# A change to a kernel

A Trainium2 kernel in Tile. Each change is traced through the code before it is run; then its result is given, and at the end why.

## The inputs

From the reference program:

~~~python
D_MODEL = 1024
BATCH = 1
SEQ = 2048
DEPTH = 1
DEC_BATCH = 8
DEC_SEQ = 16
PAST_LEN = 2048
CHUNK = 64
D_A = 1024
D_B = 1024
GMLP_CHUNK = 128
A_GROUPS = 8
A_GROUP_DIM = D_A // A_GROUPS
CONV_WIDTH = 31
CONV_HIST = CONV_WIDTH - 1
EPS = 1e-6
SPLITS = (D_A, 2 * D_A, 3 * D_A, 3 * D_A + D_B, 3 * D_A + 2 * D_B, 3 * D_A + 3 * D_B, 3 * D_A + 3 * D_B + D_MODEL)
IN_COLS = 3 * D_A + 3 * D_B + 2 * D_MODEL
kernel_name = 'streaming_gmlp_conformer_hybrid'
_first_inputs = setup_inputs
_narrow_inputs = setup_inputs
~~~

The reference program's inputs, by name, type and shape:

~~~text
x_prompt: float32 [1, 2048, 1024]
x_sample: float32 [8, 16, 1024]
state_conv: float32 [1, 8, 30, 1024]
c_prompt: float32 [1, 1024]
c_sample: float32 [8, 1024]
w_ada: float32 [1, 1024, 3072]
b_ada: float32 [1, 3072]
norm_g: float32 [1, 1024]
w_in: float32 [1, 1024, 8192]
b_in: float32 [1, 8192]
ln_v_g: float32 [1, 1024]
ln_v_b: float32 [1, 1024]
w_spatial: float32 [1, 8, 128, 128]
b_spatial: float32 [1, 8, 128]
conv_w: float32 [1, 31, 1024]
conv_b: float32 [1, 1024]
ln_c_g: float32 [1, 1024]
ln_c_b: float32 [1, 1024]
w_o_a: float32 [1, 1024, 1024]
w_o_b: float32 [1, 1024, 1024]
w_out: float32 [1, 1024, 1024]
final_g: float32 [1024]
~~~

## The kernel

This version passes the check below. Parts that the changes do not touch are left out, as marked.

~~~python
import heapq
from contextlib import ExitStack
import concourse.bass as bass
import concourse.tile as tile
from concourse import mybir
from concourse._compat import with_exitstack
from concourse.masks import make_identity
F32 = mybir.dt.float32
F32R = mybir.dt.float32r
AF = mybir.ActivationFunctionType
ALU = mybir.AluOpType
PSUM = bass.MemoryType.PSUM
P = 128
D = 1024
KC = D // P
NS = 8
LS = 16
SAMPLE = NS * LS
SEQ = 2048
TAPS = 31
HIST = TAPS - 1
EPS = 1e-6
SW = HIST + LS
UW = 800
NSLOT = 47
NRAW = 5
NUNIT = 9
ADA = [(-3, False, False), (-0.5, True, True), (0.5, False, True), (1.5, False, False)]
XD = -6
# ... lines 30 to 38 stand in the diff
GROUPS = [(0, 768, 0), (0, 768, 768), (SAMPLE, 512, 1536)]
VC = 256
class Val:
    def __init__(self, plan, tag, shape, dt, name):
        self.plan, self.tag, self.shape, self.dt, self.name = plan, tag, shape, dt, name
        self.t = None
        self.uses = 0
        self.free_at = 0.0
        self.parts = {}
    def __getitem__(self, key):
        return self.t[key]
    def part(self, key):
        if key not in self.parts:
            self.parts[key] = Part(self)
        return self.parts[key]
# ... lines 54 to 58 left out
class Op:
    __slots__ = ("eng", "cost", "fn", "vals", "due", "nb", "step", "func", "n_deps", "users",
                 "ready", "seq", "lat")
class Plan:
# ... lines 63 to 77 left out
    def op(self, eng, cost, fn, reads=(), writes=(), due=0.0, nb=-1, step=None, func=None,
           commute=False, lat=0.0):
        o = Op()
        o.eng, o.cost, o.fn, o.due, o.nb, o.step, o.func = eng, cost, fn, due, nb, step, func
        o.lat = lat
        o.users, o.ready, o.seq = [], 0.0, len(self.ops)
        deps = set()
        vals = set()
        for x in reads:
            p = x if isinstance(x, Part) else x.part(None)
            vals.add(p.val)
            deps.update(p.writers)
            p.readers.append(o)
        for x in writes:
            p = x if isinstance(x, Part) else x.part(None)
            vals.add(p.val)
            if commute and p.commuting and not p.readers:
                p.writers.append(o)
                continue
            deps.update(p.readers)
            deps.update(p.writers)
            p.writers, p.readers, p.commuting = [o], [], commute
        deps.discard(o)
        for d in deps:
            d.users.append(o)
        o.n_deps = len(deps)
        o.vals = list(vals)
        for v in vals:
            v.uses += 1
        self.ops.append(o)
        return o
    def run(self):
# ... lines 110 to 122 left out
        at = 0
# ... lines 124 to 207 left out
def c_dve(n):
    return n / 960.0 + 0.13
def c_dve2(n):
    return n / 1920.0 + 0.13
def c_act(n, fixed=0.15):
    return n / 1200.0 + fixed
# ... lines 214 to 216 left out
def encoder_kernel(ctx: ExitStack, tc: tile.TileContext, xT, hist0, cT, w_ada, w_cols, w_v,
# ... lines 218 to 228 left out
    stp = ctx.enter_context(tc.tile_pool(name="st", bufs=2, space=PSUM))
# ... lines 230 to 242 left out
    def kd(shape, name):
        v = plan.val(None, shape, F32, name)
        v.t = drp.tile(shape, F32, name=name)
        v.uses = 1 << 30
        return v
    uid = [0]
    def slot(name, dt=F32):
        uid[0] += 1
        return plan.val("u", [P, UW], dt, f"{name}_{uid[0]}")
# ... lines 252 to 268 left out
    vec = kv([P, 15 * 8 + 24], "vec")
# ... lines 270 to 276 left out
    V_NORM, V_BIN, V_LVG, V_LVB, V_CB, V_LCG, V_LCB, V_FG, V_ADA = 0, 8, 72, 80, 88, 96, 104, 112, 120
    def col(base, j):
        return vec.t[:, base + j:base + j + 1]
    def dma(out_fn, in_ap, writes, nbytes, due=0.0, nb=-1, reads=(), extra=0.0):
        return op("sp", nbytes / 340e3 + extra, lambda: nc.sync.dma_start(out=out_fn(), in_=in_ap),
                  writes=writes, reads=reads, due=due, nb=nb, lat=2.0)
# ... lines 283 to 285 left out
    step_no = [0]
# ... lines 287 to 293 left out
       reads=[vec], writes=[vec], due=-9)
    op("pool", 0.5, lambda: make_identity(nc, ident.t), writes=[ident])
    op("dve", 0.1, lambda: nc.vector.tensor_tensor(fold.t, ident.t[:, :9], ident.t[:, 9:18], op=ALU.add),
       reads=[ident], writes=[fold], due=-9)
    op("pool", 0.3, lambda: nc.gpsimd.memset(ones.t, 1.0), writes=[ones])
    op("act", 0.3, lambda: nc.scalar.activation(ones_r.t, ones.t, AF.Copy), reads=[ones], writes=[ones_r],
       due=-6)
    op("pool", 0.2, lambda: nc.gpsimd.memset(half.t, -0.5), writes=[half])
    op("act", 0.3, lambda: nc.scalar.activation(cin.t, cin.t, AF.Silu), reads=[cin], writes=[cin],
       due=-9, func="silu")
# ... lines 304 to 312 left out
    def halved(src, src_ap, hi, hi_ap, lo, lo_ap, n, due):
        op("act", c_act(n, 0.1), lambda: nc.scalar.activation(hi_ap(), src_ap(), AF.Copy),
           reads=[src], writes=[hi], due=due)
        op("dve", c_dve(n), lambda: nc.vector.tensor_tensor(
            lo_ap(), src_ap(), hi_ap().bitcast(F32), op=ALU.subtract),
           reads=[src, hi], writes=[lo], due=due + 0.1)
    def weight(src, shape, due, name):
# ... lines 320 to 323 left out
        dma(lambda: view(wr), src, [wr], n * P * 4, due=due - 2)
        halved(wr, lambda: wr.t[:, :n], wh, lambda: wh.t[:, :n], wl, lambda: wl.t[:, :n], n, due - 0.8)
        return wh, wl, view
    HB = D // 2
    kept = {}
    def weight_pair(wi, gi, due):
        us = [unit(f"w{i}") for i in range(7)]
        if wi in kept:
            store_ = kept[wi]
            for i, u in enumerate(us):
                op("sp", D * 512 / 340e3, lambda i=i, u=u: nc.sync.dma_start(
# ... lines 335 to 337 left out
        r1, r2, ss = raw("ra"), raw("rb"), raw("rs")
        for r, i in ((r1, wi), (r2, wi + 1)):
            dma(lambda r=r: r.t, w_cols[i], [r], D * 512, due=due - 3)
        def tt(o, oh, a, ah, b, bh, sign, d):
            op("dve", c_dve(HB), lambda: nc.vector.tensor_tensor(
                o.t[:, oh * HB:oh * HB + HB], a.t[:, ah * HB:ah * HB + HB], b.t[:, bh * HB:bh * HB + HB],
                op=ALU.add if sign > 0 else ALU.subtract), reads=[a, b], writes=[o], due=d)
        d = due - 1.3
        halved(r1, lambda: r1.t, us[0], lambda: us[0].t, us[1], lambda: us[1].t, D, d)
        tt(ss, 1, r2, 0, r2, 1, 1, d)
        tt(ss, 0, ss, 1, r1, 0, -1, d + 0.1)
        halved(ss, lambda: ss.t, us[2], lambda: us[2].t, us[3], lambda: us[3].t, D, d + 0.3)
        tt(r2, 0, r1, 0, r2, 0, -1, d + 0.4)
# ... lines 351 to 361 stand in the diff
        for i, u in enumerate(us):
            op("sp", D * 512 / 340e3, lambda i=i, u=u: nc.sync.dma_start(
                out=store_.t[:, i, :], in_=u.t.bitcast(F32)), reads=[u], writes=[store_.part(i)],
               due=due + 0.25 * i, lat=2.0)
        return us
    AW = 256
    def ada(name, q, at, due, whole):
        ps = bank(f"ada{name}{q}")
# ... lines 370 to 376 stand in the diff
                        nc.tensor.matmul(ps.t[:9, :AW], cin.t[:, k, :], w.t[:, z * AW:(z + 1) * AW],
                                         start=(k == 0), stop=(k == KC - 1))
                op("pe", len(ks) * 0.43, mm4, reads=[w, cin], writes=[ps], due=due)
                continue
            wh, wl = slot("wah", F32R), slot("wal", F32R)
            op("act", c_act(m, 0.1), lambda w=w, wh=wh, m=m: nc.scalar.activation(
                wh.t[:, :m], w.t[:, :m], AF.Copy), reads=[w], writes=[wh], due=due)
            op("dve", c_dve(m), lambda w=w, wh=wh, wl=wl, m=m: nc.vector.tensor_tensor(
                wl.t[:, :m], w.t[:, :m], wh.t[:, :m].bitcast(F32), op=ALU.subtract),
               reads=[w, wh], writes=[wl], due=due)
            def mm(wh=wh, wl=wl, ks=ks):
                for z, k in enumerate(ks):
                    for i, x in enumerate((wh, wl)):
                        nc.tensor.matmul(ps.t[:18, :AW], cr.t[:, k, :], x.t[:, z * AW:(z + 1) * AW],
                                         start=(k == 0 and i == 0), stop=(k == KC - 1 and i == 1))
            op("pe", len(ks) * 0.22, mm, reads=[wh, wl, cr], writes=[ps], due=due)
        a = slot("ada")
        rows = 9 if whole else 18
        op("act", 0.35, lambda: nc.scalar.activation(a.t[:rows, :AW], ps.t[:rows, :AW], AF.Copy),
           reads=[ps], writes=[a], due=due)
        def tr():
            for i in range(2):
                nc.tensor.matmul(ps.t[:, AW + 9 * i:AW + 9 * i + 9], a.t[:rows, i * P:(i + 1) * P], fold.t[:rows, :],
# ... lines 400 to 402 left out
        for i in range(2):
            j = 2 * q + i
            if name == "scale":
                op("dve", 0.2, lambda i=i, j=j: nc.vector.tensor_scalar(
                    dst.t[:, j, :], ps.t[:, AW + 9 * i:AW + 9 * i + 9], col(V_ADA + 8, j), col(V_NORM, j),
                    op0=ALU.add, op1=ALU.mult), reads=[ps, vec], writes=[dst.part(j)], due=due)
            else:
                base = V_ADA + (0 if name == "shift" else 16)
                op("dve", 0.15, lambda i=i, j=j: nc.vector.tensor_scalar(
                    dst.t[:, j, :], ps.t[:, AW + 9 * i:AW + 9 * i + 9], col(base, j), None, op0=ALU.add),
# ... lines 413 to 421 left out
    def rstd(ps, nt, due, name, scale=1.0 / D):
# ... lines 423 to 430 left out
    def over_partitions(hi, lo, cuts, due, name, scale=1.0):
# ... lines 432 to 442 left out
    def spread(r, nt, cuts, due, name, direct=False):
# ... lines 444 to 468 left out
    def both(v):
        return [v.part(0), v.part(1)]
    def split(src, n, due, name):
        hi, lo = slot(f"{name}h", F32R), slot(f"{name}l", F32R)
# ... lines 473 to 478 left out
    def product(wi, acts, cuts, name):
        st = new_step()
        wh, wl, _ = weight(w_cols[wi].rearrange("p (k c) -> p k c", k=KC), (KC, P), st, name)
        ps = pair(name)
        state = {"n": 0}
        for k in range(KC):
            hi, lo = acts[k][:2]
            reads = acts[k][2] if len(acts[k]) > 2 else [hi, lo]
            def mm(k=k, hi=hi, lo=lo):
                first, last = state["n"] == 0, state["n"] == KC - 1
                state["n"] += 1
                ks = slice(k * P, (k + 1) * P)
                for i, (a, b) in enumerate(((wh, hi), (wh, lo), (wl, hi))):
                    for z, (c0, cw_) in enumerate(cuts):
                        nc.tensor.matmul(ps.t[:, z, :cw_], a.t[:, ks], b.t[:, c0:c0 + cw_],
                                         start=first and i == 0, stop=last and i == 2)
            op("pe", 3 * len(cuts) * c_mm(cuts[0][1]), mm, reads=[wh, wl, *reads], writes=[ps], due=st + k * 0.1,
               step=st, commute=True)
        return ps, st
    def p2(v, nh):
        return v.t[:, :2 * nh].rearrange("p (a b) -> p a b", a=2)
    def halves(n):
        return [(0, n // 2), (n // 2, n // 2)]
    def strassen(wi, bias, gi, hx, n, name, func=None, table=None, off=0):
        nh = n // 2
        st = new_step()
        st2 = new_step()
        x1h, x1l, x2h, x2l, x3h, x3l, x4 = weight_pair(wi, gi, st)
# ... lines 507 to 511 left out
        def prod(wn, xn, acc, part, first, step, due):
            wh, wl, ho, lo_ = W[wn]
            xs = [hx[xn, k] for k in range(4)]
            def mm():
                for k in range(4):
                    hi, lo, xo, _ = xs[k]
                    for i, (a, o, b) in enumerate(((wh, ho, hi), (wh, ho, lo), (wl, lo_, hi))):
                        nc.tensor.matmul(acc(), a.t[:, o + k * P:o + (k + 1) * P], b.t[:, xo:xo + nh],
                                         start=first and k == 0 and i == 0, stop=k == 3 and i == 2,
                                         skip_group_check=True)
            op("pe", 12 * c_mm(nh), mm, reads=[wh, wl] + [p for x in xs for p in x[3]], writes=[part],
               due=due, step=step)
        out = [slot(f"{name}{i}") for i in range(2)]
        def half(i, z):
            return out[i].t[:, off + z * nh:off + z * nh + nh]
        def snap(i, z, due, f=AF.Identity, t=None):
            op("act", c_act(nh, 0.28), lambda: nc.scalar.activation(half(i, z), B(), f, bias=col(bias, i)),
               reads=[bk, vec], writes=[out[i].part(z)], due=due, func=t)
# ... lines 530 to 537 left out
        op("dve", c_dve(nh), lambda: nc.vector.tensor_tensor(half(1, 1), C(), half(1, 1), op=ALU.add),
           reads=[pc, out[1].part(1)], writes=[out[1].part(1)], due=st - 2)
        prod("A22", "T4", B, bk, False, st2, st2 + 0.5)
        prod("S4", "B22", C, pc, False, st2, st2 + 0.6)
        op("dve", c_dve(n), lambda: nc.vector.tensor_tensor(
            out[0].t[:, off:off + n].rearrange("p (a b) -> p a b", a=2), ac.t[:, :, :nh],
            out[0].t[:, off:off + n].rearrange("p (a b) -> p a b", a=2), op=ALU.add),
           reads=[pa, pc, *both(out[0])], writes=both(out[0]), due=st2 + 1)
        snap(1, 0, st2 + 1, func or AF.Identity, table)
        if func:
            op("act", c_act(nh), lambda: nc.scalar.activation(half(1, 1), half(1, 1), func),
               reads=[out[1].part(1)], writes=[out[1].part(1)], due=st2 + 1, func=table)
            op("act", c_act(n), lambda: nc.scalar.activation(
# ... lines 551 to 557 stand in the diff
           reads=parts_ or [v], writes=[a], due=due, lat=2.0)
    def get(x, j, n, due, nb):
        a, v = away[x, j], slot(f"{x}b")
        op("sp", n * 512 / 340e3, lambda: nc.sync.dma_start(out=v.t[:, :n], in_=a.t[:, :n]),
           reads=[a], writes=[v], due=due, nb=nb, lat=2.0)
        return v
    def segments(gi, b0, bn):
        ns, npr, p0 = GROUPS[gi]
        out = []
        if b0 < ns:
            out.append((0, b0, min(bn, ns - b0)))
        if b0 + bn > ns:
            a = max(b0, ns)
            out.append((a - b0, SAMPLE + p0 + a - ns, b0 + bn - a))
        return out
    def load_x(k, gi, b0, bn, due, nb):
        x = slot(f"x{k}")
        def go():
            for o, c, m in segments(gi, b0, bn):
                nc.sync.dma_start(out=x.t[:, o:o + m], in_=xT[k * P:(k + 1) * P, c:c + m])
        op("sp", bn * 512 / 340e3, go, writes=[x], due=due, nb=nb, lat=2.0)
        return x
    class H:
        def __init__(self, ns, n):
            self.n, self.nh = n, n // 2
            self.hi = [slot(f"h{k}h", F32R) for k in range(KC)]
            self.lo = [slot(f"h{k}l", F32R) for k in range(KC)]
            self.first = ["s", "pa"] if ns else ["pa"]
        def parts(self, k, halves_=(0, 1)):
            keys = (self.first if 0 in halves_ else []) + (["pb"] if 1 in halves_ else [])
            return [v.part(x) for v in (self.hi[k], self.lo[k]) for x in keys]
    def prepare(gi, due, nb, dr=None):
        ns, npr, _ = GROUPS[gi]
# ... lines 591 to 606 left out
        for k in range(KC):
            x = xs[k]
            dk = due + k * 0.1 if nb >= 0 else ADA[k // 2][0] + 0.05
            hi, lo = h.hi[k], h.lo[k]
# ... lines 611 to 638 left out
    def combined(h, due):
        n, nh = h.n, h.nh
        out, later = {}, []
        h3 = [[slot(f"t3{x}", F32R) for x in "hl"] for _ in range(2)]
        def two(o, oo, a, ao, b, bo, d):
            op("dve", c_dve(nh), lambda: nc.vector.tensor_tensor(
                o.t[:, oo:oo + nh], a.t[:, ao:ao + nh], b.t[:, bo:bo + nh], op=ALU.subtract),
               reads=[a, b], writes=[o], due=d)
        def parted(x, xo, m, hi, lo, o, hw, lw, d):
            op("act", c_act(m, 0.1), lambda: nc.scalar.activation(
                hi.t[:, o:o + m], x.t[:, xo:xo + m], AF.Copy), reads=[x], writes=[hw], due=d)
            op("dve", c_dve(m), lambda: nc.vector.tensor_tensor(
                lo.t[:, o:o + m], x.t[:, xo:xo + m], hi.t[:, o:o + m].bitcast(F32), op=ALU.subtract),
               reads=[x, hw], writes=[lw], due=d + 0.05)
        for k in range(4):
            d = due + k
            xa, xb = slot(f"ta{k}"), slot(f"tb{k}")
            for x, kk in ((xa, k), (xb, k + 4)):
                op("dve", c_dve(n), lambda x=x, kk=kk: nc.vector.tensor_tensor(
                    x.t[:, :n], h.hi[kk].t[:, :n].bitcast(F32), h.lo[kk].t[:, :n].bitcast(F32), op=ALU.add),
                   reads=h.parts(kk), writes=[x], due=d)
            two(xa, 0, xa, nh, xa, 0, d + 0.1)
            two(xa, nh, xb, nh, xa, nh, d + 0.2)
            two(xb, nh, xb, nh, xa, 0, d + 0.3)
            two(xb, 0, xb, 0, xb, nh, d + 0.4)
            h2 = [slot(f"t2{k}{x}", F32R) for x in "hl"]
            parted(xb, 0, n, h2[0], h2[1], 0, h2[0].part(None), h2[1].part(None), d + 0.5)
            a, b = h3[k // 2]
            z = k % 2
            parted(xa, nh, nh, a, b, z * nh, a.part(z), b.part(z), d + 0.6)
            later.append((k, xa))
            out["T4", k] = (*h2, 0, [h2[0], h2[1]])
            out["T2", k] = (*h2, nh, [h2[0], h2[1]])
            out["T3", k] = (a, b, z * nh, [a.part(z), b.part(z)])
            out["B11", k] = (h.hi[k], h.lo[k], 0, h.parts(k, (0,)))
            out["T1", k] = (h.hi[k], h.lo[k], nh, h.parts(k, (1,)))
            out["B21", k] = (h.hi[k + 4], h.lo[k + 4], 0, h.parts(k + 4, (0,)))
            out["B22", k] = (h.hi[k + 4], h.lo[k + 4], nh, h.parts(k + 4, (1,)))
        def place(d):
            for k, xa in later:
                parted(xa, 0, nh, h.hi[k], h.lo[k], nh, h.hi[k].part("pb"), h.lo[k].part("pb"), d + k * 0.1)
        return out, place
    W_U, W_GA, W_GLA, W_GLB, W_GB, W_MA, W_MB, W_OA, W_OB, W_OUT = (8 * i for i in range(10))
    B_U, B_GA, B_GLA, B_GLB, B_GB, B_MA, B_MB = (V_BIN + 8 * i for i in (0, 2, 3, 4, 5, 6, 7))
# ... lines 683 to 685 left out
    def mixing_setup():
        op("sp", 1.6, lambda: nc.sync.dma_start(out=wm.t, in_=wsT), writes=[wm], due=4, lat=2.0)
        op("sp", 1.6, lambda: nc.sync.dma_start(
            out=mix.t, in_=bsp.rearrange("h q -> (h q)").unsqueeze(0).to_broadcast([P, D]).rearrange(
# ... lines 690 to 692 left out
        for h in range(2):
# ... lines 694 to 697 left out
            for i in range(4):
                j = 4 * h + i
                op("dve", 0.27, lambda i=i, j=j, ps=ps: nc.vector.scalar_tensor_tensor(
                    mix.t[:, j, :], ps.t[:, i * P:(i + 1) * P], col(V_LVB, j), mix.t[:, j, :],
                    op0=ALU.mult, op1=ALU.add), reads=[ps, mix, vec], writes=[mix.part(j)], due=7)
    def sample_blocks(due):
        blocks = [slot("wmsA"), slot("wmsB")]
# ... lines 705 to 714 left out
        return blocks
    def group(gi, h, prep_next):
        ns, npr, p0 = GROUPS[gi]
        n = ns + npr
        nt, nh = n // P, n // 2
        last = gi == len(GROUPS) - 1
        cuts = halves(n)
        s0 = step_no[0]
        ssum = slot("dsum")
        goff = ns - HIST if ns else 0
# ... lines 725 to 731 stand in the diff
                   reads=[hist[gi - 1].part(j)] + ([gs.part("b")] if ns else []), writes=[g.part("h")],
                   due=sta + 2)
            op("act", 0.2, lambda: nc.scalar.activation(
                hist[gi].t[:, j, :], g.t[:, goff + npr:goff + npr + HIST], AF.Copy), reads=gb2,
               writes=[hist[gi].part(j)], due=sta + 3)
            put("g", j, g, npr + HIST, sta + 3, [g.part("h"), *gb2], goff)
            if ns:
                put("gs", j, gs, NS * SW, sta + 3, [gs.part("h"), gs.part("b")])
        def conv(j, at):
            g = get("g", j, npr + HIST, at - 0.5, int(at) - 3)
            if ns:
                gs = get("gs", j, NS * SW, at - 0.5, int(at) - 3)
                g3 = lambda: gs.t[:, :NS * SW].rearrange("p (s l) -> p s l", l=SW)
            dw = slot(f"dw{j}")
            op("act", c_act(npr, 0.28), lambda: nc.scalar.activation(
                dw.t[:, ns:n], g.t[:, :npr], AF.Identity, bias=col(V_CB, j), scale=cw.t[:, j, 0:1]),
               reads=[g, cw, vec], writes=[dw.part("p")], due=at)
            if ns:
                op("act", c_act(ns, 0.28), lambda: nc.scalar.activation(
                    dw.t[:, :ns].rearrange("p (s l) -> p s l", l=LS), g3()[:, :, :LS], AF.Identity,
                    bias=col(V_CB, j), scale=cw.t[:, j, 0:1]), reads=[gs, cw, vec],
                   writes=[dw.part("s")], due=at)
            for q in range(1, TAPS):
                d = at + CONV_LATE + q * CONV_RATE
                if ns:
                    op("dve", c_dve(ns), lambda q=q: nc.vector.scalar_tensor_tensor(
                        dw.t[:, :ns].rearrange("p (s l) -> p s l", l=LS), g3()[:, :, q:q + LS],
                        cw.t[:, j, q:q + 1], dw.t[:, :ns].rearrange("p (s l) -> p s l", l=LS),
                        op0=ALU.mult, op1=ALU.add), reads=[gs, cw], writes=[dw.part("s")], due=d)
                op("dve", c_dve(npr), lambda q=q: nc.vector.scalar_tensor_tensor(
                    dw.t[:, ns:n], g.t[:, q:q + npr], cw.t[:, j, q:q + 1], dw.t[:, ns:n],
                    op0=ALU.mult, op1=ALU.add), reads=[g, cw], writes=[dw.part("p")], due=d)
            dp = [dw.part("p"), dw.part("s")] if ns else [dw.part("p")]
            d = at + CONV_LATE + TAPS * CONV_RATE
            if j == 0:
                op("act", c_act(n), lambda: nc.scalar.activation(ssum.t[:, :n], dw.t[:, :n], AF.Copy),
                   reads=dp, writes=[ssum], due=at)
            else:
                op("dve", c_dve(n), lambda: nc.vector.tensor_tensor(
# ... lines 771 to 789 stand in the diff
            for i in range(2):
                j = 2 * q + i
                g, sig = gs_[i], sgs[i]
                gb2 = both(g)
                gsf = g3 = None
                if ns:
                    gs = slot(f"gs{j}")
                    gsf = [gs.part("h"), gs.part("b")]
                    def g3(gs=gs):
                        return gs.t[:, :NS * SW].rearrange("p (s l) -> p s l", l=SW)
                    dma(lambda gs=gs: gs.t[:, :NS * SW], hist0[j], gsf, P * NS * SW * 4, due=sta - 1)
                    op("dve", c_dve(ns), lambda g3=g3, g=g, sig=sig: nc.vector.tensor_tensor(
                        g3()[:, :, HIST:], g.t[:, :ns].rearrange("p (s l) -> p s l", l=LS),
                        sig.t[:, :ns].rearrange("p (s l) -> p s l", l=LS), op=ALU.mult),
                       reads=[*gb2, *both(sig)], writes=[gs.part("b")], due=sta + 1.5)
                    store(ncs[j], lambda gs=gs: gs.t[:, :NS * SW], gsf, P * NS * SW * 4, sta + 20)
                op("dve", c_dve(npr), lambda g=g, sig=sig: nc.vector.tensor_tensor(
# ... lines 807 to 818 stand in the diff
        dma(lambda: bvB.t[:, :256], bv_row[:, 768:].to_broadcast([P, 256]), [bvB], 256 * P * 4, due=step_no[0] + 4, nb=step_no[0] - 4)
        trips = [list(range(t, min(t + 3, nt))) for t in range(0, nt, 3)]
        stats = [small(f"vst{i}") for i in range((nt + 1) // 2)]
        vt = []
        for c in range(D // VC):
            c0 = c * VC
            ws_ = []
            for kb in range(2):
                src = w_v[kb * HB:(kb + 1) * HB, c0:c0 + VC].rearrange("(k p) c -> p k c", p=P)
                ws_.append(weight(src, (4, VC), step_no[0] + 1, "v"))
            row = []
            bsrc, boff = (bvB, 0) if c == 3 else (bvA, c0)
            for ti, ts in enumerate(trips):
                st = new_step()
                ps = pair(f"v{gi}_{c}_{ti}")
                m = len(ts)
                for i, t in enumerate(ts):
                    def mm(i=i, t=t, ps=ps, ws_=ws_):
                        o = ps.t.rearrange("p a b -> p (a b)")[:, i * VC:(i + 1) * VC]
                        sl = slice(t * P, (t + 1) * P)
                        for k in range(KC):
                            wh, wl, view = ws_[k // 4]
                            for z, (a, b) in enumerate(((h.hi[k], wh), (h.lo[k], wh), (h.hi[k], wl))):
                                nc.tensor.matmul(o, a.t[:, sl], view(b)[:, k % 4, :], start=k == 0 and z == 0,
                                                 stop=k == KC - 1 and z == 2, skip_group_check=True)
                    op("pe", 24 * c_mm(VC), mm, reads=[y for w in ws_ for y in w[:2]] + [
                        x for k in range(KC) for x in h.parts(k)], writes=[ps], due=st + i * 0.1, step=st)
                v = slot(f"v{c}{ti}")
                def vv(v=v, m=m):
                    return v.t[:, :m * VC].rearrange("p (a b) -> p a b", a=m)
                op("dve", c_dve(m * VC), lambda vv=vv, m=m, bsrc=bsrc, boff=boff, ps=ps: nc.vector.tensor_tensor(
                    vv(), ps.t.rearrange("p a b -> p (a b)")[:, :m * VC].rearrange("p (a b) -> p a b", a=m),
                    bsrc.t[:, boff:boff + VC].unsqueeze(1).to_broadcast([P, m, VC]), op=ALU.add),
                   reads=[ps, bsrc], writes=[v], due=st + 1.2)
                op("act", c_act(m * VC), lambda v=v, m=m: nc.scalar.activation(
# ... lines 854 to 874 left out
        op("dve", 0.15, lambda: nc.vector.tensor_scalar(rv.t[:, :nt], mvv(1), EPS, None, op0=ALU.add),
# ... lines 876 to 878 left out
        op("dve", 0.15, lambda: nc.vector.scalar_tensor_tensor(
            rv.t[:, 8:8 + nt], mvv(0), -1.0, rv.t[:, :nt], op0=ALU.mult, op1=ALU.mult),
           reads=[rv, *mvp], writes=[rv], due=dst_)
        for c in range(4):
            for ti, ts in enumerate(trips):
                v = vt[c][ti]
                for i, t in enumerate(ts):
                    op("act", c_act(VC, 0.28), lambda v=v, i=i, t=t: nc.scalar.activation(
                        v.t[:, i * VC:(i + 1) * VC], v.t[:, i * VC:(i + 1) * VC], AF.Identity,
                        bias=rv.t[:, 8 + t:9 + t], scale=rv.t[:, t:t + 1]), reads=[rv, v],
                       writes=[v.part(i)], due=dst_ + 0.5 + c)
        if ns:
            for c in range(4):
                v = vt[c][0]
                c0 = c * VC
                gb_, o_ = slot("lvg"), slot("vo")
                op("sp", 1.2, lambda gb_=gb_, c0=c0: nc.sync.dma_start(
                    out=gb_.t[:, :2 * VC].rearrange("p (a b) -> p a b", a=2),
                    in_=lnv_rows[:, c0:c0 + VC].unsqueeze(0).to_broadcast([P, 2, VC])),
                   writes=[gb_], due=dst_ + 4 + c, nb=s0 + 8, lat=2.0)
                op("dve", c_dve(VC), lambda v=v, gb_=gb_, o_=o_: nc.vector.tensor_tensor(
                    o_.t[:, :VC], v.t[:, :VC], gb_.t[:, :VC], op=ALU.mult), reads=[v.part(0), gb_],
                   writes=[o_], due=dst_ + 4 + c)
                op("dve", c_dve(VC), lambda gb_=gb_, o_=o_: nc.vector.tensor_tensor(
                    o_.t[:, :VC], o_.t[:, :VC], gb_.t[:, VC:2 * VC], op=ALU.add), reads=[o_, gb_],
                   writes=[o_], due=dst_ + 4 + c)
# ... lines 905 to 911 stand in the diff
            ps = pair(f"s{gi}_{j}")
            def mm():
                flat_ = ps.t.rearrange("p a b -> p (a b)")
                for t in range(nt):
                    v = vt[c][t // 3]
                    b = (t % 3) * VC + off
                    if ns and t == 0:
                        blk, jj = (blocks[0], j) if j < 6 else (blocks[1], j - 6)
                        rhs = blk.t[:, jj * P:(jj + 1) * P]
                    else:
                        rhs = wm.t[:, j, :]
                    nc.tensor.matmul(flat_[:, t * P:(t + 1) * P], v.t[:, b:b + P], rhs, start=True, stop=True)
            reads = [wm] + [vt[c][t // 3].part(t % 3) for t in range(nt)] + (blocks if ns else [])
            op("pe", nt * 0.217, mm, reads=reads, writes=[ps], due=st, step=st)
            r = slot(f"r{j}")
            flat = lambda: ps.t.rearrange("p a b -> p (a b)")
            if ns:
                op("dve", c_dve(ns), lambda: nc.vector.scalar_tensor_tensor(
                    r.t[:, :ns].rearrange("p (s l) -> p s l", l=LS),
                    flat()[:, :ns].rearrange("p (s l) -> p s l", l=LS), col(V_LVG, j),
                    mix.t[:, j, :LS].unsqueeze(1).to_broadcast([P, NS, LS]), op0=ALU.mult, op1=ALU.add),
                   reads=[ps, mix.part(j), vec], writes=[r], due=st + 1.5, commute=True)
            op("dve", c_dve(npr), lambda: nc.vector.scalar_tensor_tensor(
                r.t[:, ns:n].rearrange("p (t q) -> p t q", q=P),
# ... lines 936 to 952 stand in the diff
            for i in range(2):
# ... lines 954 to 971 stand in the diff
            gate_away(W_GB, B_GB, q, "gb", AF.Silu, "silu")
        sA = step_no[0]
        ya = [split(get("ya", k, n, sA - 2 + k * 0.1, sA - 3), n, sA - 0.5 + k * 0.1, f"ya{k}") for k in range(KC)]
        ma = []
        for j in range(KC):
            ps, st = product(W_OA + j, ya, cuts, f"oa{gi}_{j}")
            m = get("ma", j, n, st, st - 1)
            op("dve", c_dve(n), lambda m=m, ps=ps: nc.vector.tensor_tensor(
                p2(m, nh), ps.t[:, :, :nh], p2(m, nh), op=ALU.mult), reads=[ps, m],
               writes=[m], due=st + 1.5)
            ma.append(m)
        dl = sA + LN_DUE
        dws = [get("dw", j, n, dl + 1 + j * 0.1, s0 + 30) for j in range(KC)]
        dparts = [[d] for d in dws]
        mb_ = over_partitions(*split(ssum, n, dl, "dm"), cuts, dl + 1, "dm", 1.0 / D)
        qs = slot("dq")
        for j in range(KC):
            op("dve", c_dve(n), lambda j=j: nc.vector.tensor_tensor(
                dws[j].t[:, :n], dws[j].t[:, :n], mb_.t[:, :n], op=ALU.subtract),
               reads=both(mb_) + dparts[j], writes=dparts[j], due=dl + 2 + j * 0.1)
            sq = qs if j == 0 else slot("dsq")
            op("act", c_act(n), lambda j=j, sq=sq: nc.scalar.activation(
                sq.t[:, :n], dws[j].t[:, :n], AF.Square), reads=dparts[j], writes=[sq], due=dl + 2 + j * 0.1)
            if j:
                op("dve", c_dve(n), lambda sq=sq: nc.vector.tensor_tensor(
                    qs.t[:, :n], qs.t[:, :n], sq.t[:, :n], op=ALU.add), reads=[qs, sq], writes=[qs],
                   due=dl + 2 + j * 0.1)
        rd = spread(rstd(colsum(qs, nt, dl + 3, "dv"), nt, dl + 3, "dr"), nt, cuts, dl + 3, "dr")
        yb = []
        for j in range(KC):
            dw = dws[j]
            dj = dl + 3.5 + j * 0.4
            op("dve", c_dve(n), lambda dw=dw: nc.vector.tensor_tensor(
                dw.t[:, :n], dw.t[:, :n], rd.t[:, :n], op=ALU.mult), reads=both(rd) + dparts[j],
               writes=dparts[j], due=dj)
            op("act", c_act(n, 0.28), lambda dw=dw, j=j: nc.scalar.activation(
# ... lines 1008 to 1017 left out
        for j in range(KC):
            ps, st = product(W_OB + j, yb, cuts, f"ob{gi}_{j}")
            m = get("mb", j, n, st, st - 1)
            op("dve", c_dve(n), lambda m=m, ps=ps: nc.vector.tensor_tensor(
                p2(m, nh), ps.t[:, :, :nh], p2(m, nh), op=ALU.mult), reads=[ps, m], writes=[m], due=st + 1.5)
            op("dve", c_dve(n), lambda m=m, j=j: nc.vector.tensor_tensor(
                m.t[:, :n], m.t[:, :n], ma[j].t[:, :n], op=ALU.add), reads=[m, ma[j]], writes=[m], due=st + 1.6)
            ms.append(split(m, n, st + 1.8, f"m{j}"))
        for oc in ([(0, 384)], [(384, 256)]) if last else (cuts,):
            b0, bn = oc[0][0], sum(w for _, w in oc)
            bw = oc[0][1]
            ys, acc = [], slot("ysum")
            nsr = max(0, min(ns - b0, bn))
            for j in range(KC):
                ps, st = product(W_OUT + j, ms, oc, f"out{gi}_{b0}_{j}")
                x = load_x(j, gi, b0, bn, st, st - 1)
                gate = mods["gate"]
                if nsr:
                    op("dve", c_dve(ns), lambda j=j, ps=ps: nc.vector.tensor_tensor(
                        ps.t[:, 0, :ns].rearrange("p (s l) -> p s l", l=LS),
                        ps.t[:, 0, :ns].rearrange("p (s l) -> p s l", l=LS),
                        gate.t[:, j, 1:].unsqueeze(2).to_broadcast([P, NS, LS]), op=ALU.mult),
                       reads=[ps, gate.part(j)], writes=[ps], due=st + 1.4)
                    op("dve", c_dve(ns), lambda x=x, ps=ps: nc.vector.tensor_tensor(
                        x.t[:, :ns], ps.t[:, 0, :ns], x.t[:, :ns], op=ALU.add), reads=[ps, x],
                       writes=[x], due=st + 1.5)
                    op("dve", c_dve(bn - ns), lambda j=j, x=x, ps=ps, bn=bn: nc.vector.scalar_tensor_tensor(
                        x.t[:, ns:bn], ps.t[:, 0, ns:bn], gate.t[:, j, 0:1], x.t[:, ns:bn],
                        op0=ALU.mult, op1=ALU.add), reads=[ps, x, gate.part(j)], writes=[x], due=st + 1.5)
                else:
                    op("dve", c_dve(bn), lambda j=j, x=x, ps=ps, m=len(oc), bw=bw, bn=bn:
                       nc.vector.scalar_tensor_tensor(
                           x.t[:, :bn].rearrange("p (a b) -> p a b", a=m), ps.t[:, :m, :bw], gate.t[:, j, 0:1],
                           x.t[:, :bn].rearrange("p (a b) -> p a b", a=m), op0=ALU.mult, op1=ALU.add),
                       reads=[ps, x, gate.part(j)], writes=[x], due=st + 1.5)
                sq = acc if j == 0 else slot("ysq")
                op("act", c_act(bn), lambda x=x, sq=sq, bn=bn: nc.scalar.activation(
                    sq.t[:, :bn], x.t[:, :bn], AF.Square), reads=[x], writes=[sq], due=st + 2)
                if j:
                    op("dve", c_dve(bn), lambda sq=sq, acc=acc, bn=bn: nc.vector.tensor_tensor(
# ... lines 1058 to 1064 stand in the diff
            r = spread(rstd(colsum(acc, bt, df, "ys"), bt, df, "yr"), bt, local, df, "y", direct=end)
            for j in range(KC):
# ... lines 1067 to 1073 stand in the diff
                op("sp", bn * 512 / 340e3, out_y, reads=[y], due=df + 2, lat=2.0)
        if last:
            store(ncp, lambda: hist[gi].t, [hist[gi].part(j) for j in range(KC)], 120 * 1024, df)
        return nxt
    for q in range(4):
        due, scale_whole, shift_whole = ADA[q]
        ada("scale", q, 4 * q * D, due, scale_whole)
        ada("shift", q, (4 * q + 2) * D, due, shift_whole)
# ... lines 1082 to 1088 stand in the diff
                return None
            return prepare(gi + 1, due=s + PREP_DUE, nb=s + PREP_NB)
        h = group(gi, h, prep_next)
    plan.run()
def kernel(x_prompt, x_sample, state_conv, c_prompt, c_sample, w_ada, b_ada, norm_g,
           w_in, b_in, ln_v_g, ln_v_b, w_spatial, b_spatial, conv_w, conv_b,
           ln_c_g, ln_c_b, w_o_a, w_o_b, w_out, final_g):
    import numpy as np
    import concourse.bacc as bacc
    from concourse.bass_utils import run_bass_kernel_spmd
    def blocked(w):
        w = np.asarray(w)
        return w.reshape(KC, P, -1, P).transpose(2, 1, 0, 3).reshape(-1, P, D)
# ... lines 1102 to 1104 left out
    cols = np.concatenate([w_in0[:, :D], w_in0[:, 2 * D:]], axis=1)
    a4 = np.asarray(w_ada)[0].reshape(KC, P, 3, 4, 256)
    arrays = {
        "xT": np.concatenate([np.asarray(x_sample).reshape(SAMPLE, D), np.asarray(x_prompt)[0]], 0).T,
# ... lines 1109 to 1111 left out
        "w_ada": np.concatenate([a4[:, :, [1, 0]].transpose(1, 3, 2, 0, 4).reshape(P, -1),
                                 a4[:, :, 2].transpose(1, 2, 0, 3).reshape(P, -1)], 1),
        "w_cols": np.concatenate([blocked(cols)] + [blocked(np.asarray(w)[0]) for w in (w_o_a, w_o_b, w_out)], 0),
        "w_v": w_in0[:, D:2 * D],
# ... lines 1116 to 1120 left out
        "bv_row": np.asarray(b_in)[:, D:2 * D],
# ... lines 1122 to 1143 left out
~~~

## The check

Each version is built for the chip and then run in the instruction-level simulator with its race detector on. The run must end, and the outputs must be finite and agree with the reference within bounds. A version can fail by a data race, a semaphore race, a deadlock, NaN or inf, wrong values, a read of memory that it has not written, or a refusal by the build. The simulator fills memory that was never written with NaN and refuses most reads of bytes that still belong to an earlier tile. Tile gives a tile its slot at its first write; tiles of one tag take their slots in the order in which the code first writes them, while other ready work may be reordered; a deadlock over slots is found when the kernel is built.

## Change 1, to the kernel above

~~~diff
--- before.py
+++ after.py
@@ -30,9 +30,9 @@
 DR = -2.8
 CONV_RATE = 0.08
 CONV_LATE = 4
-CONV_FROM = (2, 12, 30)
-CONV_STEP = (7, 6.3, 4.2)
-GATE_AT = 5
+CONV_FROM = 14
+CONV_STEP = 6
+GATE_AT = 36
 LN_DUE = 0
 PREP_DUE = 14
 PREP_NB = 1
@@ -351,11 +351,7 @@
         halved(r2, lambda: r2.t, us[4], lambda: us[4].t, us[5], lambda: us[5].t, D, d + 0.7)
         tt(r1, 1, r1, 1, ss, 0, -1, d + 0.8)
         x4 = us[6]
-        op("act", c_act(HB, 0.1), lambda: nc.scalar.activation(x4.t[:, :HB], r1.t[:, HB:], AF.Copy),
-           reads=[r1], writes=[x4], due=d + 1.1)
-        op("dve", c_dve(HB), lambda: nc.vector.tensor_tensor(
-            x4.t[:, HB:], r1.t[:, HB:], x4.t[:, :HB].bitcast(F32), op=ALU.subtract),
-           reads=[r1, x4], writes=[x4], due=d + 1.2)
+        halved(r1, lambda: r1.t[:, HB:], x4.part(0), lambda: x4.t[:, :HB], x4.part(1), lambda: x4.t[:, HB:], HB, d + 1.1)
         if gi + 1 == len(GROUPS):
             return us
         store_ = kept[wi] = kd([P, 7, D], f"kept{wi}")
@@ -370,7 +366,8 @@
         for ks in (range(0, 3), range(3, 6), range(6, 8)):
             m = len(ks) * AW
             w = slot("wa")
-            dma(lambda w=w, m=m: w.t[:, :m], w_ada[:, at + ks[0] * AW:at + ks[0] * AW + m], [w], m * P * 4, due=due)
+            dma(lambda w=w, m=m: w.t[:, :m], w_ada[:, at + ks[0] * AW:at + ks[0] * AW + m], [w], m * P * 4, due=due,
+                nb=due - 2 if name == "gate" else -1)
             if whole:
                 def mm4(w=w, ks=ks):
                     for z, k in enumerate(ks):
@@ -551,7 +548,7 @@
                 out[0].t[:, off:off + n], out[0].t[:, off:off + n], func),
                reads=both(out[0]), writes=both(out[0]), due=st2 + 1.1, func=table)
         return out, st2
-    away = {(x, j): kd([P, UW], f"away_{x}{j}") for x in ("ya", "ma", "gb", "mb", "dw", "g", "gs") for j in range(KC)}
+    away = {(x, j): kd([P, UW], f"away_{x}{j}") for x in ("ya", "ma", "gb", "mb", "dw", "g", "gs", "r") for j in range(KC)}
     def put(x, j, v, n, due, parts_=None, off=0):
         a = away[x, j]
         op("sp", n * 512 / 340e3, lambda: nc.sync.dma_start(out=a.t[:, :n], in_=v.t[:, off:off + n]),
@@ -725,7 +722,7 @@
         def conv_rows(j, g, gs, sta):
             gb2 = both(g)
             if gi == 0:
-                op("pool", 0.2, lambda: nc.gpsimd.memset(g.t[:, :HIST], 0.0), writes=[g.part("h")], due=sta + 2)
+                op("pool", 0.2, lambda: nc.gpsimd.memset(g.t[:, :HIST], 0.0), writes=[g.part("h")], due=sta + 2, nb=sta - 1)
             else:
                 op("act", 0.2, lambda: nc.scalar.activation(
                     g.t[:, goff:goff + HIST], hist[gi - 1].t[:, j, :], AF.Copy),
@@ -771,19 +768,6 @@
                     ssum.t[:, :n], ssum.t[:, :n], dw.t[:, :n], op=ALU.add),
                    reads=[ssum, *dp], writes=[ssum], due=d)
             put("dw", j, dw, n, d, dp)
-        def glu_plain(j):
-            psb, stb = product(W_GLB + j, hall, cuts, f"glb{gi}_{j}")
-            sig = slot(f"sg{j}")
-            op("act", c_act(n), lambda: nc.scalar.activation(
-                p2(sig, nh), psb.t[:, :, :nh], AF.Sigmoid, bias=col(B_GLB, j)), reads=[psb, vec], writes=[sig],
-               due=stb + 1.5, func="sigmoid")
-            psa, sta = product(W_GLA + j, hall, cuts, f"gla{gi}_{j}")
-            g = slot(f"g{j}")
-            op("dve", c_dve(n), lambda: nc.vector.scalar_tensor_tensor(
-                g.t[:, HIST:HIST + n].rearrange("p (a b) -> p a b", a=2), psa.t[:, :, :nh],
-                col(B_GLA, j), p2(sig, nh), op0=ALU.add, op1=ALU.mult),
-               reads=[psa, sig, vec], writes=both(g), due=sta + 1.5)
-            conv_rows(j, g, None, sta)
         def glu(q):
             sgs, _ = block(W_GLB, B_GLB, q, "glb", AF.Sigmoid, "sigmoid")
             gs_, sta = block(W_GLA, B_GLA, q, "gla", off=0 if ns else HIST)
@@ -807,12 +791,7 @@
                     g.t[:, goff + HIST:goff + HIST + npr], g.t[:, goff + HIST:goff + HIST + npr],
                     sig.t[:, ns:n], op=ALU.mult), reads=[*gb2, *both(sig)], writes=gb2, due=sta + 1.5)
                 conv_rows(j, g, gs if ns else None, sta)
-        if gi == 0:
-            hall = [(h.hi[k], h.lo[k], h.parts(k)) for k in range(KC)]
-            for j in range(KC):
-                glu_plain(j)
-                conv(j, s0 + CONV_FROM[gi] + CONV_STEP[gi] * j)
-        hx, place = combined(h, step_no[0] + (4 if gi == 0 else 1))
+        hx, place = combined(h, step_no[0] + 1)
         blocks = sample_blocks(step_no[0] + 2) if ns else None
         bvA, bvB = slot("bvA"), slot("bvB")
         dma(lambda: bvA.t[:, :768], bv_row[:, 0:768].to_broadcast([P, 768]), [bvA], 768 * P * 4, due=step_no[0] - 0.5, nb=step_no[0] - 4)
@@ -905,7 +884,6 @@
                 store(vout[:, c0:c0 + VC], lambda o_=o_: o_.t[:, :VC], [o_], VC * 512, dst_ + 5 + c)
         def block(base, bias, q, name, func=None, table=None, off=0):
             return strassen(base + 2 * q, bias + 2 * q, gi, hx, n, f"{name}{q}", func, table, off)
-        prods = [None] * KC
         def mixed(j):
             st = new_step()
             c, off = j // 2, (j % 2) * P
@@ -936,17 +914,12 @@
                 flat()[:, ns:n].rearrange("p (t q) -> p t q", q=P), col(V_LVG, j),
                 mix.t[:, j, :].unsqueeze(1).to_broadcast([P, npr // P, P]), op0=ALU.mult, op1=ALU.add),
                reads=[ps, mix.part(j), vec], writes=[r], due=st + 1.5, commute=True)
-            pr = prods[j]
-            op("dve", c_dve(n), lambda: nc.vector.tensor_tensor(
-                pr.t[:, :n], pr.t[:, :n], r.t[:, :n], op=ALU.mult), reads=[*both(pr), r], writes=both(pr), due=st + 2)
-            put("ya", j, pr, n, st + 2.5, both(pr))
-        def glus():
-            for q in range(4):
-                glu(q)
-                for j in (2 * q, 2 * q + 1):
-                    conv(j, s0 + CONV_FROM[gi] + CONV_STEP[gi] * j)
-        if gi == 1:
-            glus()
+            put("r", j, r, n, st + 2)
+        for q in range(4):
+            glu(q)
+            for j in (2 * q, 2 * q + 1):
+                conv(j, s0 + CONV_FROM + CONV_STEP * j)
+                mixed(j)
         for q in range(4):
             gu, _ = block(W_U, B_U, q, "u", AF.Gelu_apprx_tanh, "gelu")
             sg, stg = block(W_GA, B_GA, q, "ga", AF.Silu, "silu")
@@ -954,18 +927,15 @@
                 op("dve", c_dve(n), lambda a=gu[i], b=sg[i]: nc.vector.tensor_tensor(
                     a.t[:, :n], a.t[:, :n], b.t[:, :n], op=ALU.mult), reads=both(gu[i]) + both(sg[i]),
                    writes=both(gu[i]), due=stg + 2)
-                prods[2 * q + i] = gu[i]
-            if q:
-                mixed(2 * q - 2)
-                mixed(2 * q - 1)
+                r = get("r", 2 * q + i, n, stg - 1, stg - 3)
+                op("dve", c_dve(n), lambda a=gu[i], r=r: nc.vector.tensor_tensor(
+                    a.t[:, :n], a.t[:, :n], r.t[:, :n], op=ALU.mult), reads=[*both(gu[i]), r],
+                   writes=both(gu[i]), due=stg + 2.2)
+                put("ya", 2 * q + i, gu[i], n, stg + 2.5, both(gu[i]))
         def gate_away(base, bias, q, x, func, table):
             o, st = block(base, bias, q, x, func, table)
             for i in range(2):
                 put(x, 2 * q + i, o[i], n, st + 2.5, both(o[i]))
-        mixed(KC - 2)
-        mixed(KC - 1)
-        if gi == 2:
-            glus()
         for q in range(4):
             gate_away(W_MA, B_MA, q, "ma", AF.Sigmoid, "sigmoid")
             gate_away(W_MB, B_MB, q, "mb", AF.Sigmoid, "sigmoid")
@@ -1058,7 +1028,7 @@
                         acc.t[:, :bn], acc.t[:, :bn], sq.t[:, :bn], op=ALU.add), reads=[acc, sq], writes=[acc],
                        due=st + 2)
                 ys.append(x)
-            df = step_no[0] + 3
+            df = step_no[0] + (3 if last else 0.6)
             bt = bn // P
             local = [(c - b0, w) for c, w in oc]
             end = last and b0 + bn == n
@@ -1067,7 +1037,7 @@
                 y = ys[j]
                 op("dve", c_dve(bn), lambda y=y, j=j, r=r, bn=bn: nc.vector.scalar_tensor_tensor(
                     y.t[:, :bn], y.t[:, :bn], col(V_FG, j), r.t[:, :bn], op0=ALU.mult, op1=ALU.mult),
-                   reads=[y, vec] + [r.part(i) for i in range(len(oc))], writes=[y], due=df + (1 if b0 + bn == n else 4))
+                   reads=[y, vec] + [r.part(i) for i in range(len(oc))], writes=[y], due=df + (4 if last and b0 + bn < n else 1))
                 def out_y(y=y, j=j, b0=b0, bn=bn):
                     for o, c, m in segments(gi, b0, bn):
                         nc.sync.dma_start(out=yT[j * P:(j + 1) * P, c:c + m], in_=y.t[:, o:o + m])
@@ -1082,7 +1052,7 @@
     h = prepare(0, due=0, nb=-1, dr=DR)
     mixing_setup()
     for q in range(4):
-        ada("gate", q, (16 + 2 * q) * D, GATE_AT + q, False)
+        ada("gate", q, (16 + 2 * q) * D, GATE_AT + 4 * q, False)
     for gi in range(len(GROUPS)):
         def prep_next(s, gi=gi):
             if gi + 1 == len(GROUPS):
~~~

### Trace

1. The hunks in order.
 - `CONV_FROM`, `CONV_STEP`: tuples become the scalars 14 and 6. `GATE_AT` goes from 5 to 36.
 - `weight_pair`: the two explicit ops that fill `x4` become one `halved` call on `x4.part(0)` and `x4.part(1)`.
 - `ada`: the weight DMA gains `nb`, for the gate only.
 - `away`: eight more DRAM tensors, under "r".
 - `conv_rows`: the memset gains `nb`.
 - `glu_plain` and its group-0 loop go. `combined` gets a due of +1 in every group.
 - `mixed` stores `r` to DRAM. `prods` and `glus` go. One loop runs `glu`, `conv`, `mixed`, and the u/ga loop reads `r` back.
 - Final norm: two due values change. Gate: spacing of 4.

2. Scalars. The only printed use is `conv(j, s0 + CONV_FROM + CONV_STEP * j)`: j=0 gives s0+14, j=3 gives s0+32, j=7 gives s0+56. The printed indexed uses `CONV_FROM[gi]` sit in removed lines, so no subscript of an int remains there.

3. `x4`: how does `halved` record its accesses? It issues an ACT op with `reads=[src], writes=[hi]` and a DVE op with `reads=[src, hi], writes=[lo]`. Here hi is `x4.part(0)` and lo is `x4.part(1)`. Their ranges are `x4.t[:, :512]` and `x4.t[:, 512:]`, both inside 800 columns only if 1024 fits. Correction: 1024 exceeds UW=800, but these tiles come from `unit(...)`, whose lines are left out, and `u.t` is stored whole into a `[P, 7, D]` tensor, so a unit is D wide. The ranges fit. The ACT copy writes the first half before DVE reads it through part 0, so this pair is ordered.

4. Who reads `x4`, and under which key? `op` resolves every operand by `p = x if isinstance(x, Part) else x.part(None)`. `part` looks up `self.parts[key]`, and a new key makes a fresh `Part`. Thus `x4.part(None)`, `x4.part(0)` and `x4.part(1)` are three separate records, and nothing in `op` merges them. A whole-value read gathers only `p.writers` of the None record.
 The rest of the kernel respects this: `both(v)` is written out wherever halves were written, `reads=[rv, *mvp]` names parts, and `h2[0].part(None)` is passed where a whole read follows.

5. The first reader is in `weight_pair` itself, for groups 0 and 1 when the weight is not yet kept: `nc.sync.dma_start(out=store_.t[:, i, :], in_=u.t.bitcast(F32)), reads=[u], writes=[store_.part(i)]`.
 - i=0: u=us[0]. The writer was `halved(r1, ..., us[0], ...)`, whole, so the None record holds it. Dependency present.
 - i=3: us[3], written whole as lo. Dependency present.
 - i=6: u=us[6]=x4. The None record has never been written, because the only writers went to parts 0 and 1. `store_.part(6)` is new and has neither reader nor writer. So deps is empty and `o.n_deps` is 0.
 Before the change the same store depended on the DVE op, which wrote `[x4]`.

6. The second reader is `prod`: `reads=[wh, wl] + ...`. The table W stands in left-out lines, but `mm` uses `a.t[:, ...]` on its entries, and the values returned by `weight_pair` are Vals. A Val entry for x4 again resolves to the None record, so the PE product lacks the edge to the ACT and DVE ops that fill the weight halves. It is held back only by its other operands and its step.

7. Could some other edge order the i=6 store after the fill? The op list has per-engine order at most, and the store is on "sp" while the writers are on "act" and "dve". The raw slot r1 is not among the store's reads. The store has no `nb`, so it keeps the default of -1. Its due is `due + 0.25 * 6` = due+1.5, against due-0.2 for the ACT copy and due-0.1 for the DVE subtraction. Due is passed as a scheduling value; the printed `op` turns none of it into a dependency. The body of `run` is left out, so how firmly due is kept is not visible.

8. What follows if the store is issued first? In group 0 every first use of a weight pair, 4 trips each of glb, gla, u, ga, ma, mb and gb, makes one store with no dependencies: 28 in all. The SP stream has idle stretches whenever loads lack raw slots (NRAW is 5) or wait for `nb`. The stores for us[0] to us[5] wait for their writers in those stretches, while the x4 store has no writer to wait for. The fn then reads a unit that no instruction has written. Tile orders accesses by the order in which it receives them, so it would put the later writes after the read rather than before it. The DMA would copy unwritten or stale bytes to `kept`, for groups 1 and 2 to load. If all 28 happened to be emitted after their fills, Tile's own tracking would order them correctly.

9. Gate. `nb=due - 2` gives 34, 38, 42 and 46. Group 0 runs 8 v steps, then 6 per trip of the new loop (two `strassen` with two steps each, two `mixed`), 24 in all, then 16 for u/ga and 24 for ma, mb and gb, before the three output phases. The gate is first read in the out phase, past step 80, and its reads name `gate.part(j)`, so dependency and time both agree.

10. Group 0 through `glu`. ns=0, so `off=HIST` and columns 30 to 797 of 800 are used. The memset writes `g.part("h")`, columns 0 to 29, and `put` reads `[g.part("h"), *gb2]`. `conv` reads the whole value returned by `get`, which wrote it whole. All keys match. The memset is on SBUF, which GpSimd may write.

11. The `r` path. `mixed` writes `[r]` whole, both ops with `commute=True` when ns is nonzero: columns 0..127 and 128..639 are disjoint. `put("r", j, r, n, st + 2)` has no parts_, so it reads `[v]`, the None record, which has both writers. `get` reads `[a]`, written by `put` under the same key. In the next group `put` writes `[a]` and collects the earlier reader. For j=0, 3 and 7 `mixed` stands in program order before the `get`. The multiply reads `*both(gu[i]), r`, correct keys again. The DMA is SBUF to DRAM and back, which is allowed.

12. Slot pressure. v tiles are now released by `mixed` inside the glu loop, and `r` no longer waits for `prods`. The slot logic is left out, so a deadlock can be neither shown nor excluded. The final-norm due changes alter no operands.

13. Weighing. The `r` round trip, the gate timing and the group-0 glu close by matching keys. The `x4` change does not: its parts are written while the store, as printed, reads the whole value, so the planner has no edge from fill to store. Whether an early issue occurs rests on the unseen `run`, but 28 unguarded stores give it many chances. The likely first sign is a read of a unit tile before its first write; wrong weights or NaN in the S4 product would be later consequences. The forecast is a failure by reading unwritten memory.

Verdict before the run: it reads memory that it has not written, or goes out of bounds (chance of passing: 24 in 100).

### Result

The version read memory that it had not written, or went out of bounds.

~~~text
RuntimeError: Attempt to read data for sbuf tensor w6231_1377 (id: 190) accessed memory that's potentially conflicting with
  - wl215_1075 (line 182, id: 175)
~~~

## Trying a fix

Steps 4 to 6 found it: w6231_1377 (id 190) is likely `us[6]`, read through the unwritten None record while wl215_1075 (id 175, its line 182) holds the bytes. Writing whole `x4` in `halved` supplies the edges for both the store and `prod`, whose table W is left out.

~~~diff
--- before.py
+++ after.py
@@ -352,5 +352,5 @@
         tt(r1, 1, r1, 1, ss, 0, -1, d + 0.8)
         x4 = us[6]
-        halved(r1, lambda: r1.t[:, HB:], x4.part(0), lambda: x4.t[:, :HB], x4.part(1), lambda: x4.t[:, HB:], HB, d + 1.1)
+        halved(r1, lambda: r1.t[:, HB:], x4, lambda: x4.t[:, :HB], x4, lambda: x4.t[:, HB:], HB, d + 1.1)
         if gi + 1 == len(GROUPS):
             return us
~~~

The ACT copy now writes the None record, the DVE subtraction reads and rewrites it, and `deps.discard(o)` removes the self-edge. The store and the products then depend on the subtraction. No tile or use is added. The new edges do change the emitted order, so a slot deadlock that the early reads hid, or a fault in the `r` or gate path, could still show. Those paths use matching keys, which makes a pass likely. Chance of passing: 80 in 100.

The patched version passed the check.

The run confirms that writing `x4` whole removes the early read, and the build finds no slot deadlock; nothing was run on a chip. The patch cures the fault. Only the two part keys are given up: the subtraction already waited for the copy. Naming both parts beside the whole value in every reader was an alternative. No hunk was tested alone.

## Why change 1 failed

The rule comes from the kernel's code: `op` orders by `Part` records, so a reader gets an edge only from writes under its own key. In the original kernel `writes=[x4]` on both ops gave that protection. Results on a chip would be at risk too (inferred, not run): a read emitted ahead of the fill takes another tile's bytes as weight data, and Tile orders the later write behind it.

The trace in hindsight. Steps 4 and 5 decided it, and both hold. The counts of steps 8 and 9 hold too: 28 stores (7 products, 4 trips), and 72 steps before the output phases. Steps 6 and 13 lean on the left-out table W for which product uses `x4`. Steps 7 and 8 lean on the unseen `run`; the result bears out an early read, while which instruction made it stays open. The slot doubt of step 12 is settled by the patched version's build, and the `r` path, only for the simulator, by its run. No second fault showed.

To carry over. When a write is narrowed from a whole value to named parts in a hand-written dependency planner, look up every reader's key: a whole-value read gets no edge from part writes if the records are not merged.
